# A change to a kernel

A Trainium2 kernel in raw Bass. Each change is traced through the code before it is run; then its result is given, and at the end why.

## The inputs

From the reference program:

~~~python
D_MODEL = 1024
BATCH = 1
SEQ = 512
DEPTH = 2
N_MIXERS = 2
N_A = (DEPTH + 1) // 2
N_B = DEPTH // 2
HG_EXPAND = 128
HG_HEADS = D_MODEL // 128
HG_FDIM = HG_HEADS * HG_EXPAND
HG_VDIM = D_MODEL // HG_HEADS
HG_CHUNK = 64
FOX_HEAD_DIM = 64
FOX_HEADS = D_MODEL // FOX_HEAD_DIM
FOX_BLOCK = 128
D_FF = 4 * D_MODEL
N_MOD = 6
EPS = 1e-6
kernel_name = "hybrid_hgrn2_fox_adaln_block"
_drawn_inputs = setup_inputs
def setup_inputs(seed: int = 0) -> dict:
    key = jax.random.key(seed)
    ks = jax.random.split(key, 20)
    D, F = D_MODEL, HG_FDIM
    nrm = jax.random.normal
    return {
        "x": nrm(ks[0], (BATCH, SEQ, D), jnp.float32),
        "c": nrm(ks[1], (BATCH, D), jnp.float32),
        "w_mod": nrm(ks[2], (DEPTH, D, N_MOD * D), jnp.float32) * (0.5 * D ** -0.5),
        "b_mod": nrm(ks[3], (DEPTH, N_MOD * D), jnp.float32) * 0.02,
        "norm1_w": 1.0 + 0.05 * nrm(ks[4], (DEPTH, D), jnp.float32),
        "norm2_w": 1.0 + 0.05 * nrm(ks[5], (DEPTH, D), jnp.float32),
        "hg_w_in": nrm(ks[6], (N_A, D, 2 * F + 2 * D), jnp.float32) * D ** -0.5,
        "hg_w_out": nrm(ks[7], (N_A, D, D), jnp.float32) * D ** -0.5,
        "hg_lb": 0.5 * nrm(ks[8], (DEPTH + 1, F), jnp.float32),
        "hg_gn_w": 1.0 + 0.05 * nrm(ks[9], (N_A, HG_VDIM), jnp.float32),
        "fox_w_in": nrm(ks[10], (N_B, D, 4 * D + FOX_HEADS), jnp.float32) * D ** -0.5,
        "fox_b_f": jax.random.uniform(ks[11], (N_B, FOX_HEADS), jnp.float32, 1.0, 4.0),
        "fox_qn_w": 1.0 + 0.05 * nrm(ks[12], (N_B, FOX_HEAD_DIM), jnp.float32),
        "fox_kn_w": 1.0 + 0.05 * nrm(ks[13], (N_B, FOX_HEAD_DIM), jnp.float32),
        "fox_w_out": nrm(ks[14], (N_B, D, D), jnp.float32) * D ** -0.5,
        "mlp_w1": nrm(ks[15], (DEPTH, D, D_FF), jnp.float32) * D ** -0.5,
        "mlp_w2": nrm(ks[16], (DEPTH, D_FF, D), jnp.float32) * D_FF ** -0.5,
        "final_w": 1.0 + 0.05 * nrm(ks[17], (D,), jnp.float32),
    }
def setup_inputs(seed=0):
    import zlib
    import numpy as np
    out = dict(_drawn_inputs(seed))
    spreads = {}
    factors = {'norm1_w': 3.949,
     'hg_lb': 8.0,
     'hg_gn_w': 4.854,
     'fox_qn_w': 21.494,
     'fox_kn_w': 8.0,
     'norm2_w': 4.5}
    for name, (base, spread) in spreads.items():
        noise = np.random.default_rng([zlib.crc32(name.encode()), seed]).standard_normal(out[name].shape)
        drawn = base * np.exp(spread * noise) if base else spread * noise
        out[name] = __import__('jax').numpy.asarray(drawn.astype(out[name].dtype))
    for name, factor in factors.items():
        out[name] = (out[name] * factor).astype(out[name].dtype)
    return out
~~~

## The kernel

This version passes the check below. Parts that the changes do not touch are left out, as marked.

~~~python
import numpy as np
import concourse.bass as bass
import concourse.mybir as mybir
from concourse.alu_op_type import AluOpType as ALU
from contextlib import ExitStack
F32 = mybir.dt.float32
F32R = mybir.dt.float32r
BF16 = mybir.dt.bfloat16
U8 = mybir.dt.uint8
ACT = mybir.ActivationFunctionType
AX = mybir.AxisListType
P = 128
T = 512
TT = T // P
D = 1024
# ... lines 16 to 18 left out
DH = 64
GROUPS = 4
GH = 2
FH = 4
GW = D // GROUPS
FF = 4 * D
HALF = FF // 2 // P
Q_IN, Q_OUT, Q_MLP = 0, 8, 10
LAYER_QUADS = 26
# ... lines 28 to 35 left out
def build(nc, x_t, stream, mod_rows, w_forget, params, out_t):
    keep = ExitStack()
    with keep:
        def sem(name):
            return keep.enter_context(nc.semaphore(name))
        def sb(name, shape, dt, ctx=keep):
            return ctx.enter_context(nc.sbuf_tensor(name, shape, dt))
# ... lines 43 to 53 left out
        ident = sb("ident", [P, P], F32)
        identb = sb("identb", [P, P], BF16)
        causal = sb("causal", [P, P], BF16)
        mhalf = sb("mhalf", [P, 32], F32)
        ssq = sb("ssq", [P, 64], F32)
        rst = sb("rst", [P, 64], F32)
        den = sb("den", [P, 64], F32)
        meand = sb("meand", [P, 2], F32)
# ... lines 62 to 73 stand in the diff
        modf = sb("modf", [P, 2 * KT, D], F32, head0)
        xn = sb("xn", [P, KT, T], F32, head0)
        head0.close()
        hq, hk, hf = (sb(n, [P, 2 * GH, T], F32, hg) for n in ("hq", "hk", "hf"))
        hv = sb("hv", [P, TT, T], F32, hg)
        hgate = sb("hgate", [P, GH, T], F32, hg)
# ... lines 80 to 87 left out
        mlp0.close()
        layer0.close()
        fox = ExitStack()
        h2 = [sb(n, [P, KT, T], F32R, fox) for n in ("h2hi", "h2lo")]
        qkt = [sb(n, [P, TT, GW], F32, fox) for n in ("qt", "kt")]
        qk_hi = [sb(n, [P, 2, T], F32R, fox) for n in ("qhi", "khi")]
# ... lines 94 to 100 stand in the diff
        y1 = [sb(n, [P, KT, T], F32R, fox) for n in ("y1hi", "y1lo")]
        fox.close()
        mlp1 = ExitStack()
        a1 = [sb(n, [P, HALF, T], F32R, mlp1) for n in ("a1hi", "a1lo")]
        h3 = [sb(n, [P, KT, T], F32R, mlp1) for n in ("h3hi", "h3lo")]
        mlp1.close()
        fscr = nc.dram_tensor("negf", [HEADS, T], F32).ap()
        c_bank = keep.enter_context(nc.psum_tensor("bank01", [P, 2 * T], F32))
        ps = [c_bank[:, T * i:T * i + T] for i in range(2)]
# ... lines 110 to 141 left out
        ff_r, ff_sq, ff_hi, ff_lo = (sem(n) for n in ("ff_r", "ff_sq", "ff_hi", "ff_lo"))
        f_w, f_wl, f_pe, f_ln, f_out, f_dram = (
            sem(n) for n in ("f_w", "f_wl", "f_pe", "f_ln", "f_out", "f_dram"))
        f_bc = [sem(f"f_bc{i}") for i in range(2)]
        fx_q, fx_v, fx_g = (sem(n) for n in ("fx_q", "fx_v", "fx_g"))
        fss = sem("fss")
# ... lines 148 to 156 stand in the diff
        NORM0_BANKS = ps[2:4]
        OUT_UPD, MLP_UPD, LAST_UPD = 12, 8, 10
        UPD_AT = [0, 12, 20, 30, 42, 50]
        SQ_AT = {1: 0, 2: 12, 3: 22, 4: 34}
        ADD_AT = {1: 0, 2: 9, 3: 16, 4: 25}
        SUMS_BANK = {1: (0, 6), 2: (2, 3), 3: (0, 6), 4: (2, 3)}
# ... lines 163 to 178 left out
        UNITS = FH * TT
        full = [[i] for i in range(10)] + [[10, 11], [12, 13], [14, 15]]
        HALVES = [full] * (GROUPS - 1) + [[[0], [1], [2], [3]] + [[]] * 9]
        ENDS = [[[i // 2 for i in slot if i % 2] for slot in step] for step in HALVES]
        FHALVES = [[[u] for u in range(UNITS)]] * (GROUPS - 1) + [[[0], [1], [2], [], [3]] + [[]] * (UNITS - 5)]
# ... lines 184 to 186 left out
        TURN_BANKS = [(3, 7, 6, 7)] + [(6, 4, 5, 6)] * (GROUPS - 2) + [(6, 4, 5, 5)]
        def unit(u):
            return u // (2 * TT), u // 2 % TT, u % 2
        def turns_done(s, f, w):
            return 4 * s + TURN_ORDER.index((f, w)) + 1
        def turn_of(s, u):
# ... lines 193 to 197 left out
            return (s + ahead, f, w) if s + ahead < GROUPS else None
        def turn_bank(s, f, w):
            return TURN_BANKS[s][TURN_ORDER.index((f, w))]
        def dense_of(s, b):
            if s < 0:
                return "qkv"[b // 2 - 1], b % 2, (4, 6, 1)[b // 2 - 1]
            if s == GROUPS - 1:
                return "g", b % 2, 6
# ... lines 206 to 212 stand in the diff
        def col(t, i):
            return t[:, bass.ds(i, 1)]
        def cols(t, i):
            return t[:, P * i:P * (i + 1)]
        def second_halves(t, m):
            return t.rearrange("p (b h m) -> p b h m", h=2, m=m)[:, :, 1, :]
        def ended(s, slot, ends):
            s_, slot = (s, slot - 1) if slot else (s - 1, len(ends[0]) - 1)
            return [(s_, b) for b in ends[s_][slot]] if s_ >= 0 else []
        block = keep.enter_context(nc.Block())
        @block.sync
        def _(sp):
# ... lines 225 to 272 left out
        def _(act):
# ... lines 274 to 286 left out
            def square_half(n, th, t):
# ... lines 288 to 290 left out
                square(n, upd, 0, add, t, part(th), sqb)
# ... lines 292 to 329 left out
            def hg_dense(s, b):
# ... lines 331 to 338 left out
                elif b < 4:
# ... lines 340 to 342 left out
                elif b < 6:
                    S.activation(hf[:, at, :], ps[6 + j][:, :], ACT.Sigmoid)
                    S.activation(hk[:, at, :], ps[6 + j][:, :], ACT.Sigmoid, scale=-1.0).then_inc(ev_f, 1)
                elif b == 7:
                    for i in range(2):
                        S.activation(hv[:, 2 * i:2 * i + 2, GW * (g % 2):GW * (g % 2) + GW],
                                     ps[(4 if g else 2) + i][:, :].rearrange("p (t v) -> p t v", v=GW), ACT.Copy).then_inc(ev_v, 1)
# ... lines 350 to 438 left out
            L = LAYER_QUADS
# ... lines 440 to 442 left out
            def fox_evict(s, b):
# ... lines 444 to 447 left out
                if what == "g":
                    S.activation(gs[:, j, :], ps[bank + j][:, :], ACT.Copy).then_inc(fx_g, 1)
# ... lines 450 to 461 left out
                elif what == "v" and j:
                    for i in range(2):
                        S.activation(vt[:, 2 * i:2 * i + 2, GW * (g % 2):GW * (g % 2) + GW],
                                     ps[bank + i][:, :].rearrange("p (t v) -> p t v", v=GW), ACT.Copy).then_inc(fx_v, 1)
# ... lines 466 to 468 left out
            def exponents(s, u):
                n, c = P * (unit(u)[1] + 1), UNITS * s + u
                act.wait_ge(s_ns, c + 1)
                if c >= 2:
                    act.wait_ge(s_tr, c - 1)
                S.activation(prob[:, u % 2, 0:n], scr[u % 2][:, 0:n], ACT.Exp, scale=-1.0,
                             bias=small[:, c:c + 1], accum_out=den[:, c:c + 1]).then_inc(s_p, 1)
            def gates(s):
                act.wait_ge(fx_g, 2 * s + 2)
                S.activation(gs[:, :, :], gs[:, :, :], ACT.Sigmoid).then_inc(f_gate, 1)
# ... lines 479 to 482 left out
            def y_upper(s):
                for f in range(2):
                    act.wait_ge(fy_t, 2 * s + f + 1)
                    S.activation(y1[0][:, 2 * s + f, :], (acc, sqb)[f][:, :], ACT.Copy).then_inc(fy_hi, 1)
# ... lines 487 to 490 left out
            S.activation(gs[:, 0, :], ps[0][:, :], ACT.Abs, bias=par[:, C_BF:C_BF + 1]).then_inc(ac, 1)
            act.wait_ge(ac, 1)
            S.activation(gs[:, 0, :], gs[:, 0, :], ACT.Exp, scale=-1.0).then_inc(ac, 1)
            act.wait_ge(ac, 2)
            S.activation(gs[:, 0, :], gs[:, 0, :], ACT.Ln, bias=1.0).then_inc(f_ln, 1)
            fox_evict(-1, 5)
            act.wait_ge(f_out, 1)
            act.dma_start(fscr, gs[0:HEADS, 1, :]).then_inc(f_dram, 16)
# ... lines 499 to 507 left out
            for s in range(GROUPS):
                if s + 1 < GROUPS:
                    if s >= 1:
                        act.wait_ge(s_ns, UNITS * s)
# ... lines 512 to 531 left out
        def _(pool):
            G.memset(ident[:, :], 0.0).then_inc(gp, 1)
# ... lines 534 to 540 left out
            G.tensor_copy(identb[:, :], ident[:, :]).then_inc(gp, 1)
# ... lines 542 to 570 left out
            def root(ready, ready_at, n, done, at=0):
                pool.wait_ge(ready, ready_at)
                G.tensor_tensor(rst[:, at:at + n], ssq[:, at:at + n], mhalf[:, 0:n], ALU.pow).then_inc(done, 1)
# ... lines 574 to 578 left out
            for k in range(SCALES, KT):
                pool.wait_ge(modf_in[KT + k], 16)
                G.tensor_tensor(modf[:, KT + k, :], modf[:, KT + k, :], cb[:, :], ALU.mult).then_inc(scale_mul, 1)
# ... lines 582 to 585 left out
            for s in range(GROUPS):
                p0 = 2 * (s % 2)
                for slot in range(len(ENDS[s])):
                    if 1 <= slot < SPLITS - 1:
                        m = 1 << (slot - 1)
                        shape = [P, T // (2 * m), m]
                        for j in range(GH):
# ... lines 593 to 596 left out
                            G.tensor_tensor(kv[:, :, 0, :], kv[:, :, 0, :], tv[:, :, 1, 0:1].broadcast_to(shape),
                                            ALU.mult).then_inc(kup if last else kread, 1)
                            if not last:
                                pool.wait_ge(kread, 14 * s + 2 * (slot - 1) + j + 1)
                                pool.wait_ge(qup, 18 * s + 2 * slot + j + 1)
                                G.tensor_tensor(tv[:, :, 0, 0], tv[:, :, 0, 0], tv[:, :, 1, 0],
                                                ALU.mult).then_inc(kup, 1)
# ... lines 604 to 618 left out
        def _(pe):
# ... lines 620 to 662 left out
            def sums(n, th):
# ... lines 664 to 666 left out
                for i in range(2):
                    PE.matmul(bank[:, i:i + 1], cols(acc, 2 * th + i), meand[:, 0:1], start=i == 0, stop=False,
                              skip_group_check=True)
                for i in range(2):
                    mm = PE.matmul(bank[:, i:i + 1], cols(sqb, 2 * th + i), meand[:, 0:1], start=False, stop=True,
                                   skip_group_check=True)
# ... lines 673 to 737 left out
            def hg_core(s, slot):
                p0 = 2 * (s % 2)
                for j in range(GH):
# ... lines 741 to 776 left out
                    elif slot == 10:
# ... lines 778 to 784 left out
                        for i, (a, b, lhs, rhs) in enumerate(parts):
                            mm = PE.matmul(o[:, a:b], lhs, rhs, start=i == 0, stop=i == len(parts) - 1,
                                           skip_group_check=True)
                        mm.then_inc(o_pe, 1)
                    elif slot == 11:
                        pe.wait_ge(o_ev, 2 * s + j + 1)
                        for t in range(TT):
                            mm = PE.matmul(ps[0][:, 4 * j + t:4 * j + t + 1], cols(kk, t), meand[:, 1:2],
# ... lines 793 to 795 left out
                    else:
                        pe.wait_ge(g_rst, s + 1)
                        for t in range(TT):
                            root = rst[:, 4 * j + t:4 * j + t + 1]
                            mm = PE.matmul(cols(ps[1 + 2 * j], t), root.broadcast_to([P, P]), ident[:, :],
                                           start=True, stop=True)
                        mm.then_inc(g_bc, 1)
            def w_out_begin(quad, y, first, end):
                for i in range(first, end):
                    j, k = divmod(i, EARLY)
                    if k == 0:
                        split(quad, j)
                    product(ps[4 + j][:, :], j, k, [y[0][:, k, :], y[1][:, k, :]], k == 0, False)
            def w_out(quad, y, y_done, upd0, n):
                pe.wait_ge(*y_done)
                for j in range(4):
                    for k in range(EARLY, KT):
# ... lines 813 to 816 left out
                for j in range(4):
                    pe.wait_ge(x_upd, upd0 + j + 1)
                    between = {0: {5: lambda: sums(n, 0)}, 1: {5: lambda: spread(n, 0)}}.get(j)
                    half_block(quad + 1, j, ps[4 + j], y, 1, between=between).then_inc(pe_blk, 1)
            done = 0
            for s in range(GROUPS):
                for slot, halves in enumerate(HALVES[s]):
# ... lines 824 to 826 left out
                    if s == GROUPS - 1 and HPIECES[slot]:
                        if done == 0:
                            pe.wait_ge(y_lo, EARLY)
                            pe.wait_ge(ev_g, 2 * GROUPS)
                            pe.wait_ge(ev_v, 2 * GROUPS)
                        w_out_begin(Q_OUT, y0, done, done + HPIECES[slot])
                        done += HPIECES[slot]
            def mlp(layer, h, a, n):
                base = layer * LAYER_QUADS + Q_MLP
                for half in range(2):
                    first = 0
                    if half == 0:
                        for th in range(2):
                            for pair in range(2):
                                for k in range(KT):
                                    if pair == 0:
                                        pe.wait_ge(h_lo, h_at(n, th, k))
                                    for j in (2 * pair, 2 * pair + 1):
# ... lines 845 to 850 left out
                                    if th == 0 and k == 3:
                                        (sums, spread)[pair](n, 1)
# ... lines 853 to 866 left out
                for th in range(2):
                    for j in range(4):
                        out = ps[(0, 6)[th] + j // 2]
                        between = {0: {5: lambda: sums(n, 0)}, 1: {5: lambda: spread(n, 0)}}.get(j) if th else None
                        mm = half_block(quad, j, out, a, th, k0=KT * (j % 2), first=j % 2 == 0, last=j % 2 == 1,
                                        between=between)
                        if th:
                            mm.then_inc(pe_blk, 1)
                        elif j % 2:
                            mm.then_inc(pe_half, 1)
            w_out(Q_OUT, y0, (y_lo, KT), 0, 1)
            mlp(0, h1, a0, 1)
            L = LAYER_QUADS
            def fox_half(s, i, between=None):
                b, half = i // 2, i % 2
                n, g = 4 * L + 6 + 8 * s + b, s + 1
                what, j, bank = dense_of(s, b)
                if half == 0 and s >= 0 and j == 0:
# ... lines 885 to 888 left out
                    elif what == "k":
                        pe.wait_ge(*((fx_v, 2 * g) if s else (fx_q, 4)))
                        pe.wait_ge(f_lo, turns_done(s, 1, 1))
                    elif s == GROUPS - 1:
                        pe.wait_ge(fx_v, 2 * g)
                    elif what == "g":
# ... lines 895 to 898 left out
                if what == "g":
                    half_feature(n, half, bank + j, h2, between)
                else:
                    quarter_token(n, 2 * j + half, bank, h2, between)
            def turn(s, f, w):
                bank = ps[turn_bank(s, f, w)]
                pe.wait_ge(f_nrm, 4 * s + 2 * w + 2)
                if s:
# ... lines 907 to 909 left out
                    elif (f, w) == (0, 1):
                        pe.wait_ge(fx_g, 2 * s - 1)
                    elif (f, w) == (1, 0):
                        pe.wait_ge(fx_g, 2 * s)
                    elif s < GROUPS - 1:
                        pe.wait_ge(fx_v, 2 * s + 2)
                elif f and w:
                    pe.wait_ge(f_lo, 2)
                for t in range(TT):
                    mm = PE.transpose(cols(bank, t), cols(qkt[w][:, t, :], f), ident[:, :])
                mm.then_inc(f_tr, 1)
            def scores(s, pair):
                f, i, _ = unit(2 * pair)
                c = UNITS * s + 2 * pair
                if i == 0:
                    pe.wait_ge(f_lo, max(turns_done(s, f, 0), turns_done(s, f, 1)))
                if c:
                    pe.wait_ge(s_ns, c)
                n = P * (i + 1)
                for m, (q, k) in enumerate(((qk_hi[0], qk_hi[1]), (qk_hi[0], qk_lo[1]), (qk_lo[0], qk_hi[1]))):
                    for b in range(2):
                        head = slice(DH * b, DH * b + DH)
                        PE.matmul(ps[3 * b][:, 0:n], q[head, f, P * i:P * i + P], k[head, f, 0:n],
                                  start=m == 0, stop=False, skip_group_check=True)
                for b in range(2):
                    PE.matmul(ps[3 * b][:, n - P:n], identb[:, :], causal[:, :],
# ... lines 936 to 972 stand in the diff
                    split((n + k // 4) // 4, j)
                w0 = slice(GW * (k % 4), GW * (k % 4) + GW)
                for t in (2 * th, 2 * th + 1):
                    o = ps[bank + th][:, GW * (t % 2):GW * (t % 2) + GW]
                    hh, hl = cols(h2[0][:, k, :], t), cols(h2[1][:, k, :], t)
                    PE.matmul(o, hh, whi[:, j, w0], start=k == 0 and t % 2 == 0, stop=False, skip_group_check=True)
                    PE.matmul(o, hl, whi[:, j, w0], start=False, stop=False, skip_group_check=True)
                    mm = PE.matmul(o, hh, wlo[:, j, w0], start=False, stop=k == KT - 1, skip_group_check=True)
# ... lines 981 to 983 left out
            for th in range(2):
                for k in range(KT):
                    pe.wait_ge(h_lo, h_at(2, th, k))
                    token_half(4 * L, 4, th, k)
                    wh, wl = cols(wfs[0], k), cols(wfs[1], k)
                    PE.matmul(ps[0][:, part(th)], wh, h2[0][:, k, part(th)], start=k == 0, stop=False)
                    PE.matmul(ps[0][:, part(th)], wh, h2[1][:, k, part(th)], start=False, stop=False)
                    mm = PE.matmul(ps[0][:, part(th)], wl, h2[0][:, k, part(th)], start=False, stop=k == KT - 1)
# ... lines 992 to 995 left out
                for k in range(KT):
                    token_half(4 * L + 2, 6, th, k)
# ... lines 998 to 1005 left out
            done = 0
            for s in range(GROUPS):
                for u in range(UNITS):
                    if u % 2 and u + 1 < UNITS:
                        scores(s, (u + 1) // 2)
                    elif u % 2 and s + 1 < GROUPS:
                        scores(s + 1, 0)
                    between = None
# ... lines 1014 to 1022 stand in the diff
                    for i in FHALVES[s][u] if s or u else ():
                        fox_half(s, i, between)
                    if s == GROUPS - 1 and FPIECES[u]:
                        if done == 0:
                            pe.wait_ge(fy_lo, EARLY)
                        if done <= 2 * EARLY < done + FPIECES[u]:
# ... lines 1029 to 1040 stand in the diff
            spread(4, 1)
        @block.vector
        def _(dve):
            chain = [0]
            def link(ins):
                chain[0] += 1
                ins.then_inc(dv, 1)
                dve.wait_ge(dv, chain[0])
            def eps_var(bank_cols, n, at=0):
                return V.tensor_scalar(ssq[:, at:at + n], bank_cols, EPS, None, ALU.add)
            def normed_0(k):
                return V.tensor_tensor(xn[:, k, :], x[:, k, :], NORM0_BANKS[1][:, :], ALU.mult)
# ... lines 1053 to 1059 left out
            def normed_tokens(n, th, first, end, h, shift):
                if first == 0:
                    dve.wait_ge(n_bc, norm_at(n, th))
                for k in range(first, end):
                    if KT * th + k >= 4:
                        dve.wait_ge(h_lo, h_at(n, th, k) - 4)
                    V.scalar_tensor_tensor(out=t_buf(th, k), in0=x[:, k, part(th)],
                                           scalar=gain[:, KT * n + k:KT * n + k + 1],
                                           in1=ps[SPREAD_BANK[n][th]][:, 0:TH], op0=ALU.mult, op1=ALU.mult).then_inc(h_t, 1)
# ... lines 1069 to 1074 left out
            def modulation(mq, j):
# ... lines 1076 to 1079 left out
                V.tensor_tensor_reduce(out=mring[:, s, :], in0=mring[:, s, :], in1=cb[:, :], scale=1.0, scalar=0.0,
                                       op0=ALU.mult, op1=ALU.add, accum_out=dots[:, j:j + 1]).then_inc(mod_used, 1)
# ... lines 1082 to 1087 left out
            def lower_ahead(n):
                lower(n // 4 + 1, n % 4)
            def add_bias(lo_, hi_):
                link(V.tensor_tensor(mod[:, lo_:hi_], mod[:, lo_:hi_], par[:, C_BMOD + lo_:C_BMOD + hi_], ALU.add))
            def gains(i, norm_col, scale_col):
                link(V.scalar_tensor_tensor(out=gain[:, KT * i:KT * i + KT], in0=mod[:, scale_col:scale_col + KT],
                                            scalar=1.0, in1=par[:, norm_col:norm_col + KT],
                                            op0=ALU.add, op1=ALU.mult))
# ... lines 1096 to 1100 left out
            link(V.tensor_tensor(small[:, 0:8], lb[0], lb[1], ALU.max))
            link(V.tensor_tensor(small[:, 8:16], small[:, 0:8], lb[2], ALU.max))
            for i in range(3):
                ins = V.tensor_tensor(lbc[:, KT * i:KT * i + KT], lb[i], small[:, 8:16], ALU.subtract)
            ins.then_inc(lb_mx, 1)
            V.tensor_scalar(qkw[:, :], par[:, C_QN:C_QN + 1], DH ** -0.5, None, ALU.mult)
            dve.wait_ge(lb_ex, 1)
            link(V.tensor_tensor(small[:, 0:8], lbc[:, 32:40], lbc[:, 40:48], ALU.add))
            link(V.tensor_tensor(small[:, 8:16], small[:, 0:8], lbc[:, 24:32], ALU.add))
            link(V.reciprocal(small[:, 16:24], small[:, 8:16]))
            V.tensor_tensor(lbc[:, 0:8], lbc[:, 24:32], small[:, 16:24], ALU.mult)
            link(V.tensor_tensor(lbc[:, 8:16], small[:, 0:8], small[:, 16:24], ALU.mult))
            V.tensor_scalar(small[:, 24:32], par[:, C_BMOD + SC1:C_BMOD + SC1 + KT], 1.0, None, ALU.add)
            for i in range(4):
# ... lines 1115 to 1117 left out
                b = (sqb, acc)[i % 2][:, :]
                link(V.tensor_tensor(b, x[:, 2 * i + 1, :], x[:, 2 * i + 1, :], ALU.mult))
                dve.wait_ge(sq0, i + 1)
                V.tensor_tensor(b, b, scr[i % 2][:, :], ALU.add).then_inc(add0, 1)
            def first_gain(k, total):
                return V.tensor_scalar(gain[:, k:k + 1], total, small[:, 24 + k:25 + k], par[:, C_N1 + k:C_N1 + k + 1],
                                       ALU.add, ALU.mult)
            def row_dot(m):
                dve.wait_ge(modf_in[m], 16)
                return V.tensor_tensor_reduce(out=modf[:, m, :], in0=modf[:, m, :], in1=c_bank[:, :], scale=1.0,
                                              scalar=par[:, C_BMOD + m:C_BMOD + m + 1] if m < KT else 0.0,
                                              op0=ALU.mult, op1=ALU.add, accum_out=mod[:, m:m + 1])
            dve.wait_ge(cb_in, 2)
            link(row_dot(SC1))
            first_gain(0, mod[:, SC1:SC1 + 1])
            dve.wait_ge(n_sum, 1)
            eps_var(NORM0_BANKS[0][:, 0:TT], TT).then_inc(n_var, 1)
            lower(0, 0)
            row_dot(SH1).then_inc(h_t, 1)
            link(row_dot(SC1 + 1))
# ... lines 1138 to 1145 left out
            link(row_dot(SC1 + 2))
# ... lines 1147 to 1155 left out
            def hg_dense(s, b):
                n, g, j = 6 + 8 * s + b, s + 1, b % 2
                if b in (4, 5):
# ... lines 1159 to 1161 left out
                    V.tensor_scalar(hf[:, at, :], hf[:, at, :], lbc[:, 8 + c:9 + c], lbc[:, c:c + 1],
                                    ALU.mult, ALU.add)
                    V.tensor_scalar(hk[:, at, :], hk[:, at, :], lbc[:, 8 + c:9 + c], None, ALU.mult).then_inc(kf, 1)
                if s < 0:
                    lower_ahead(n)
                elif n > 6:
                    lower_ahead(n - 1)
                modulation(n // 4, n % 4)
                if n == 31:
                    lower_ahead(31)
            def hg_core(s, slot):
                p0 = 2 * (s % 2)
                lv, m = slot, 1 << max(slot - 1, 0)
                for j in range(GH):
                    q, f = hq[:, p0 + j, :], hf[:, p0 + j, :]
                    if slot < SPLITS - 1:
# ... lines 1178 to 1180 left out
                        if lv == 0:
                            V.tensor_tensor(q, q, f, ALU.mult).then_inc(qup, 1)
                            V.tensor_tensor(ad, bank, ident[:, :].unsqueeze(1).broadcast_to([P, TT, P]),
                                            ALU.mult).then_inc(sel, 1)
# ... lines 1185 to 1187 left out
                        V.tensor_tensor(qv[:, :, 1, :], qv[:, :, 1, :],
                                        tv[:, :, 0, 0:1].broadcast_to([P, T // (2 * m), m]), ALU.mult).then_inc(qup, 1)
# ... lines 1190 to 1195 left out
                    elif slot == 10:
                        dve.wait_ge(o_ev, 2 * s + j + 1)
                        dve.wait_ge(ev_g, 2 * s + j + 1)
                        V.tensor_tensor(hgate[:, j, :], hgate[:, j, :], q, ALU.mult).then_inc(hgo, 1)
# ... lines 1200 to 1202 left out
                elif slot == 12:
                    for j in range(GH):
# ... lines 1205 to 1208 left out
                        V.scalar_tensor_tensor(out=scr[j][:, :], in0=hgate[:, j, :], scalar=par[:, C_GN:C_GN + 1],
                                               in1=ps[1 + 2 * j][:, :], op0=ALU.mult, op1=ALU.mult).then_inc(y_t, 1)
# ... lines 1211 to 1215 left out
            for s in range(GROUPS):
                for slot in range(len(ENDS[s])):
                    hg_core(s, slot)
                    for s_, b in ended(s, slot, ENDS):
                        hg_dense(s_, b)
            def update(t, bank, cols_, gate):
                V.scalar_tensor_tensor(out=x[:, t, cols_], in0=ps[bank][:, cols_], scalar=mod[:, gate + t:gate + t + 1],
                                       in1=x[:, t, cols_], op0=ALU.mult, op1=ALU.add).then_inc(x_upd, 1)
            def added(square_at, cols_):
                dve.wait_ge(x_sq, square_at)
                V.tensor_tensor(acc[:, cols_], acc[:, cols_], sqb[:, cols_], ALU.add).then_inc(x_acc, 1)
            def turnover(n, q0, gate, half0, h, shift):
# ... lines 1228 to 1230 left out
                for t in range(full_):
                    dve.wait_ge(pe_blk, 4 * q0 + per * (t + 1))
                    update(t, 4 + t % (4 // per), all_, gate)
                    for i in range(per):
                        lower_ahead(4 * q0 + per * t + i)
# ... lines 1236 to 1247 left out
                def low_of(t):
                    for i in range(per):
                        lower_ahead(4 * q0 + per * t + i)
# ... lines 1251 to 1281 left out
            def finished(th):
                dve.wait_ge(n_bc, norm_at(4, th))
                for k in range(KT):
                    V.scalar_tensor_tensor(out=x[:, k, part(th)], in0=x[:, k, part(th)],
                                           scalar=par[:, C_FIN + k:C_FIN + k + 1],
                                           in1=ps[SPREAD_BANK[4][th]][:, 0:TH], op0=ALU.mult, op1=ALU.mult).then_inc(out_t_ready, 1)
            def first_part(q0, gate, start_at):
                with dve.Fori(0, 4) as q:
                    for j in range(0, 4, 2):
                        n = q * 2 + j // 2
                        dve.wait_ge(pe_blk, (q + q0) * 4 + j + 2)
                        V.scalar_tensor_tensor(out=tile(x, n), in0=ps[4 + j // 2][:, :], scalar=col(mod, n + gate),
                                               in1=tile(x, n), op0=ALU.mult, op1=ALU.add).then_inc(x_upd, 1)
# ... lines 1295 to 1306 left out
            def mlp(layer, a, gate, half0, h, shift):
                base = layer * LAYER_QUADS + Q_MLP
                for half in range(2):
                    with dve.Fori(0, 4) as q:
                        for j in range(4):
                            n = q * 4 + (32 * layer + 16 * half + j)
                            dve.wait_ge(ff_r, n + 1)
                            V.tensor_tensor(scr[j % 2][:, :], scr[j % 2][:, :], scr[j % 2][:, :], ALU.mult).then_inc(ff_sq, 1)
# ... lines 1315 to 1328 left out
            turnover(1, Q_OUT, G1, 0, h1, SH2)
            mlp(0, a0, G2, 4, h2, 48 + SH1)
            L = LAYER_QUADS
            def sums(g, w):
                for i in range(2):
                    dve.wait_ge(fx_q, 4 * g + 2 * w + i + 1)
                    V.tensor_reduce(out=ssq[:, 16 * w + 8 * i:16 * w + 8 * i + 8],
                                    in_=(sqb, acc)[i][:, :].rearrange("p (a d) -> p a d", d=DH), axis=AX.X,
# ... lines 1337 to 1339 left out
                    V.tensor_scalar(ssq[:, at], ssq[:, at], 1.0 / DH, EPS, ALU.mult, ALU.add).then_inc(f_var, 1)
            def normed(g, w):
                for i in range(2):
                    dve.wait_ge(f_rst, 4 * g + 2 * w + i + 1)
                    v = qkt[w][:, 2 * i:2 * i + 2, :].rearrange("p t (a d) -> p (t a) d", d=DH)
                    V.tensor_tensor(v, v, rst[:, 16 * w + 8 * i:16 * w + 8 * i + 8].unsqueeze(2).broadcast_to([P, 8, DH]),
                                    ALU.mult).then_inc(f_nrm, 1)
            def scored(c):
                dve.wait_ge(s_pe, c + 1)
                if c >= 2:
                    dve.wait_ge(s_p, c - 1)
            def biased(c):
                s, u = divmod(c, UNITS)
                f, i, b = unit(u)
# ... lines 1354 to 1356 left out
                scored(c)
                V.memset(dots[:, c % 4:c % 4 + 1], 0.0)
                V.tensor_tensor_reduce(out=scr[b][:, 0:n], in0=ps[3 * b][:, 0:n],
                                       in1=fb[:, FH * (s % 2) + 2 * f + b, 0:n], scale=-1.0, scalar=3e38,
                                       op0=ALU.add, op1=ALU.min, accum_out=small[:, c:c + 1]).then_inc(s_ns, 1)
            def turned(s, u):
# ... lines 1363 to 1369 stand in the diff
                V.scalar_tensor_tensor(out=qk_lo[w][:, f, :], in0=ps[turn_bank(s, f, w)][:, :],
# ... lines 1371 to 1395 stand in the diff
            lower_ahead(4 * L)
            link(V.memset(prob[:, 0, :], 1.0))
            sums(0, 0)
            lower_ahead(4 * L + 1)
            dve.wait_ge(ac, 1)
            link(V.tensor_scalar(scr[0][:, :], ps[0][:, :], par[:, C_BF:C_BF + 1], 0.0, ALU.add, ALU.min))
            dve.wait_ge(f_ln, 1)
            link(V.tensor_tensor(scr[1][:, :], gs[:, 0, :], scr[0][:, :], ALU.subtract))
            V.tensor_tensor_scan(out=gs[:, 1, :], data0=prob[:, 0, :], data1=scr[1][:, :], initial=0.0,
                                 op0=ALU.mult, op1=ALU.add).then_inc(f_out, 1)
            normed(0, 0)
            sums(0, 1)
            lower_ahead(4 * L + 2)
            normed(0, 1)
            turned_low(0, 0, 0)
            turned_low(0, 0, 1)
# ... lines 1412 to 1417 stand in the diff
                    c = UNITS * s + u
# ... lines 1419 to 1431 stand in the diff
                        y_lower(s - 1)
                    if s + 1 < GROUPS:
                        for w in range(2):
                            if u == 5 + 4 * w:
                                sums(s + 1, w)
# ... lines 1437 to 1449 stand in the diff
            turnover(3, LAYER_QUADS + Q_OUT, 48 + G1, 6, h3, 48 + SH2)
            mlp(1, a1, 48 + G2, 10, None, None)
_INS = ("x_t", "stream", "mod_rows", "w_forget", "params")
def _laid_out(i):
    def feature_block(w, n):
        return w[:, P * n:P * n + P].reshape(KT, P, P).transpose(1, 0, 2).reshape(P, D)
    def token_blocks(w, c0):
        part = w[:, c0:c0 + GW].reshape(2, 4, P, GW).transpose(0, 2, 1, 3)
# ... lines 1458 to 1460 left out
    for layer in range(2):
# ... lines 1462 to 1464 left out
        for g in range(GROUPS):
            if g and layer == 0:
                blocks += gate_blocks(g - 1)
            if layer == 0:
                for part in (0, 1):
                    blocks += [feature_block(hg_in, 8 * part + 2 * g + j) for j in range(2)]
                blocks += token_blocks(hg_in, 2 * D + GW * g)
            else:
                for part in range(2):
                    blocks += token_blocks(fox_in, D * part + GW * g)
                if g:
                    blocks += gate_blocks(g - 1)
                blocks += token_blocks(fox_in, 2 * D + GW * g)
        blocks += gate_blocks(GROUPS - 1)
# ... lines 1479 to 1517 left out
~~~

## The check

Each version is built for the chip and then run in the instruction-level simulator with its race detector on. The run must end, and the outputs must be finite and agree with the reference within bounds. A version can fail by a data race, a semaphore race, a deadlock, NaN or inf, wrong values, a read of memory that it has not written, or a refusal by the build. The simulator fills memory that was never written with NaN and refuses most reads of bytes that still belong to an earlier tile.

## Change 1, to the kernel above

~~~diff
--- before.py
+++ after.py
@@ -62,12 +62,14 @@
         scr = [sb(f"scr{i}", [P, T], F32) for i in range(2)]
         sqb = sb("sqb", [P, T], F32)
         acc = sb("acc", [P, T], F32)
+        sb("spacer0", [P, 32], F32)
         layer0 = ExitStack()
         mring = sb("mring", [P, 2, D], F32, layer0)
         cb = sb("cb", [P, D], F32, layer0)
         masks = sb("masks", [P, MASKED, P], U8, layer0)
         lbc = sb("lbc", [P, 6 * KT], F32, layer0)
         mtmp = sb("mtmp", [P, P], F32, layer0)
+        sb("spacer1", [P, 16], F32, layer0)
         hg = ExitStack()
         h0 = [sb(n, [P, KT, T], F32R, hg) for n in ("h0hi", "h0lo")]
         head0 = ExitStack()
@@ -94,7 +96,7 @@
         qk_lo = [sb(n, [P, 2, T], F32R, fox) for n in ("qlo", "klo")]
         vt = sb("vt", [P, TT, 2 * GW], F32, fox)
         gs = sb("gs", [P, 2, T], F32, fox)
-        ot = sb("ot", [P, TT, GW], F32, fox)
+        ot = sb("ot", [P, T], F32, fox)
         prob = sb("prob", [P, 2, T], F32, fox)
         pT = sb("pT", [P, 2, T], F32, fox)
         fb = sb("fb", [P, 2 * FH, T], F32, fox)
@@ -148,9 +150,8 @@
         f_gate = sem("f_gate")
         f_var, f_rst, f_nrm, f_tr, f_te, f_lo = (
             sem(n) for n in ("f_var", "f_rst", "f_nrm", "f_tr", "f_te", "f_lo"))
-        s_pe, s_ns, s_p, s_tr, s_pt, s_pv, s_rd, s_o = (
-            sem(n) for n in ("s_pe", "s_ns", "s_p", "s_tr", "s_pt", "s_pv", "s_rd", "s_o"))
-        ot_tr = sem("ot_tr")
+        s_pe, s_ns, s_p, s_n, s_tr, s_pt, s_pv, s_o = (
+            sem(n) for n in ("s_pe", "s_ns", "s_p", "s_n", "s_tr", "s_pt", "s_pv", "s_o"))
         fy_t, fy_hi, fy_lo = (sem(n) for n in ("fy_t", "fy_hi", "fy_lo"))
         out_t_ready, out_done = sem("out_t_ready"), sem("out_done")
         TH = T // 2
@@ -206,7 +207,7 @@
             return "qkgv"[b // 2], b % 2, (4, 6, 4, 6)[b // 2]
         EARLY = KT - KT // GROUPS
         HPIECES = [0, 0, 0, 0, 2, 2, 2, 2, 2, 2, 4, 4, 4]
-        FPIECES = [0, 0, 0, 2, 0, 2, 1, 2, 1, 1, 1, 1, 1, 1, 1, 2]
+        FPIECES = [0, 0, 0, 2, 0, 2, 1, 2, 1, 2, 1, 2, 1, 2, 1, 2]
         V, S, G, PE = nc.vector, nc.scalar, nc.gpsimd, nc.tensor
         def tile(t, i):
             return t[:, bass.ds(i, 1), :].rearrange("p o n -> p (o n)")
@@ -936,37 +937,29 @@
                               start=False, stop=True, skip_group_check=True).then_inc(s_pe, 1)
             def transposes(s, u):
                 c = UNITS * s + u
-                pe.wait_ge(s_p, c + 1)
+                pe.wait_ge(s_n, c + 1)
                 if c >= 1:
                     pe.wait_ge(s_pt, c)
                 else:
                     pe.wait_ge(fx_v, 2)
-                if s and u == 1:
-                    pe.wait_ge(fy_t, 2 * s)
                 for t in range(unit(u)[1] + 1):
                     mm = PE.transpose(cols(ps[1], t), cols(prob[:, u % 2, :], t), ident[:, :])
                 mm.then_inc(s_tr, 1)
-            def values(s, u):
-                f, i, b = unit(u)
-                pe.wait_ge(s_pt, UNITS * s + u + 1)
-                if u == 0:
+            def values(s, pair):
+                f, i, _ = unit(2 * pair)
+                pe.wait_ge(s_pt, UNITS * s + 2 * pair + 2)
+                if pair == 0:
                     pe.wait_ge(fx_v, 2 * s + 2)
-                    pe.wait_ge(fy_t, 2 * s)
-                if u % (2 * TT) == 0:
-                    pe.wait_ge(s_o, 2 * s + f)
-                v0 = GW * (s % 2) + DH * (2 * f + b)
-                o0 = GW * b + DH * i
+                    if s:
+                        pe.wait_ge(fy_t, 2 * s)
+                elif pair == TT:
+                    pe.wait_ge(s_o, s + 1)
                 for t in range(i + 1):
-                    mm = PE.matmul(ps[2][:, o0:o0 + DH], cols(pT[:, u % 2, :], t),
-                                   vt[:, t, v0:v0 + DH], start=t == 0, stop=t == i, skip_group_check=True)
+                    for b in range(2):
+                        v0 = GW * (s % 2) + DH * (2 * f + b)
+                        mm = PE.matmul(ps[2][DH * b:DH * b + DH, P * i:P * i + P], vt[:, t, v0:v0 + DH],
+                                       cols(pT[:, b, :], t), start=t == 0, stop=t == i, skip_group_check=True)
                 mm.then_inc(s_pv, 1)
-            def turn_o(s, units_done):
-                pe.wait_ge(s_o, 2 * s + 2)
-                pe.wait_ge(s_pt, units_done)
-                for f in range(2):
-                    for t in range(TT):
-                        mm = PE.transpose(cols(ps[2 - f], t), cols(ot[:, t, :], f), ident[:, :])
-                    mm.then_inc(ot_tr, 1)
             def token_half(n, bank, th, k):
                 j = (n + k // 4) % 4
                 if th == 0 and k % 4 == 0:
@@ -1014,9 +1007,6 @@
                     if turn_of(s, u):
                         def between():
                             turn(*turn_of(s, u))
-                    elif s and u == 0:
-                        def between():
-                            turn_o(s - 1, UNITS * s + 1)
                     if s == u == 0:
                         fox_half(0, 0, between)
                     transposes(s, u)
@@ -1029,12 +1019,9 @@
                             pe.wait_ge(fx_g, 2 * GROUPS)
                         w_out_begin(L + Q_OUT, y1, done, done + FPIECES[u])
                         done += FPIECES[u]
-                    if u >= 1:
-                        values(s, u - 1)
-                values(s, UNITS - 1)
-            w_out_begin(L + Q_OUT, y1, done, done + 4)
-            turn_o(GROUPS - 1, UNITS * GROUPS)
-            w_out_begin(L + Q_OUT, y1, done + 4, 4 * EARLY)
+                    if u % 2:
+                        values(s, u // 2)
+            w_out_begin(L + Q_OUT, y1, done, 4 * EARLY)
             w_out(L + Q_OUT, y1, (fy_lo, KT), UPD_AT[3], 3)
             mlp(1, h3, a1, 3)
             sums(4, 1)
@@ -1363,7 +1350,7 @@
                 n, c = P * (unit(u)[1] + 1), UNITS * s + u
                 dve.wait_ge(s_tr, c + 1)
                 if c >= 2:
-                    dve.wait_ge(s_pv, c - 1)
+                    dve.wait_ge(s_pv, c // 2)
                 V.tensor_copy(pT[:, u % 2, 0:n], ps[1][:, 0:n]).then_inc(s_pt, 1)
             def turned_low(s, f, w):
                 dve.wait_ge(f_te, turns_done(s, f, w))
@@ -1371,25 +1358,22 @@
                                        scalar=(qkw[:, 0:1], par[:, C_KN:C_KN + 1])[w],
                                        in1=qk_hi[w][:, f, :].bitcast(F32), op0=ALU.mult,
                                        op1=ALU.subtract).then_inc(f_lo, 1)
-            def heads_out(s, f):
-                c = UNITS * s + 2 * TT * f
-                over = rst[:, 32 + 8 * f:40 + 8 * f]
-                dve.wait_ge(s_pv, c + 2 * TT)
-                V.reciprocal(over, den[:, c:c + 2 * TT]).then_inc(s_rd, 1)
-                dve.wait_ge(s_rd, 2 * s + f + 1)
-                if s and f == 0:
-                    dve.wait_ge(ot_tr, 2 * s)
-                for b in range(2):
-                    ins = V.tensor_tensor(ot[:, :, P * f + DH * b:P * f + DH * b + DH],
-                                          ps[2][:, GW * b:GW * b + GW].rearrange("p (t d) -> p t d", d=DH),
-                                          over.rearrange("p (t b) -> p t b", b=2)[:, :, b:b + 1].broadcast_to([P, TT, DH]),
-                                          ALU.mult)
-                ins.then_inc(s_o, 1)
+            def scaled(c):
+                u = c % UNITS
+                n = P * (unit(u)[1] + 1)
+                over = rst[:, 32 + u:33 + u]
+                dve.wait_ge(s_p, c + 1)
+                link(V.reciprocal(over, den[:, c:c + 1]))
+                V.tensor_scalar(prob[:, u % 2, 0:n], prob[:, u % 2, 0:n], over, None, ALU.mult).then_inc(s_n, 1)
+            def half_out(s):
+                dve.wait_ge(s_pv, UNITS // 2 * s + TT)
+                V.tensor_copy(ot[:, :], ps[2][:, :]).then_inc(s_o, 1)
             def gated(s):
+                dve.wait_ge(f_gate, s + 1)
                 for f in range(2):
-                    dve.wait_ge(ot_tr, 2 * s + f + 1)
-                    dve.wait_ge(f_gate, s + 1)
-                    V.tensor_tensor((acc, sqb)[f][:, :], ps[2 - f][:, :], gs[:, f, :], ALU.mult).then_inc(fy_t, 1)
+                    if f:
+                        dve.wait_ge(s_pv, UNITS // 2 * s + 2 * TT)
+                    V.tensor_tensor((acc, sqb)[f][:, :], (ot, ps[2])[f][:, :], gs[:, f, :], ALU.mult).then_inc(fy_t, 1)
             def y_lower(s):
                 for f in range(2):
                     half_y(2 * s + f, (acc, sqb)[f], fy_hi, fy_lo, y1)
@@ -1412,6 +1396,7 @@
             lower_ahead(4 * L + 3)
             biased(0)
             biased(1)
+            scaled(0)
             lower_ahead(4 * L + 4)
             for s in range(GROUPS):
                 for u in range(UNITS):
@@ -1419,13 +1404,12 @@
                     ahead = u % 2 and c + 1 < UNITS * GROUPS
                     if ahead:
                         biased(c + 1)
-                    if u == 2 * TT + 1:
-                        heads_out(s, 0)
-                    if s and u == 0:
-                        heads_out(s - 1, 1)
+                    if u % 2 == 0:
+                        scaled(c + 1)
                     turned(s, u)
                     if ahead:
                         biased(c + 2)
+                        scaled(c + 1)
                     if s and u == 0:
                         gated(s - 1)
                     if s and u == 1:
@@ -1437,13 +1421,14 @@
                             if u == 7 + 4 * w:
                                 normed(s + 1, w)
                     for s_, b in ended(s, u, FENDS):
-                        n = 4 * L + 6 + 8 * s_ + b
-                        lower_ahead(n - 1)
-                        if n == 4 * L + 31:
-                            lower_ahead(n)
+                        if s < GROUPS - 1 or b == 0:
+                            lower_ahead(4 * L + 6 + 8 * s_ + b - 1)
+                    if s == GROUPS - 1 and u in (2 * TT - 2, 2 * TT):
+                        lower_ahead(4 * L + 30 + u // 2 - TT + 1)
                     if turn_of(s, u):
                         turned_low(*turn_of(s, u))
-            heads_out(GROUPS - 1, 1)
+                    if u == 2 * TT:
+                        half_out(s)
             gated(GROUPS - 1)
             y_lower(GROUPS - 1)
             dve.wait_ge(fy_lo, KT)
~~~

### Trace

1. Hunks in order.
   - Two dummy SBUF tensors, `spacer0` (128 B per partition, kept) and `spacer1` (64 B, in `layer0`).
   - `ot` goes from `[P, TT, GW]` to `[P, T]`, half the bytes.
   - Semaphore `s_n` added; `s_rd` and `ot_tr` removed.
   - `FPIECES` reshaped.
   - PE: `transposes` waits on `s_n`; `values` works per pair and writes `ps[2]` feature-major; `turn_o` and its calls removed.
   - DVE: `turned` waits `s_pv` at `c // 2`; `heads_out` is replaced by `scaled` and `half_out`; `gated` reads `ot` or `ps[2]`.
   - DVE main loop: `scaled` calls added, the `lower_ahead` calls under `ended` rewritten, `half_out` placed at u = 8.

2. Space. Spacers add 192 B; `ot` shrinks by 2048 B within `fox`. Growth is small. `spacer0` holds no data and nothing reads it.

3. Matmul shape in `values`. `lhsT` is `vt[:, t, v0:v0 + DH]` (K=128, M=64), `rhs` is `cols(pT[:, b, :], t)` (K=128, N=128), output is `ps[2][64b:64b+64, 128i:128i+128]`. The result is head dim by query, with head 2f+b on partitions 64b onward, which is feature block f. Can the b groups clear each other, being interleaved with `start=t == 0`? The Trainium skill's PSUM page says the zero region is the bank times the written quadrants; b=0 covers quadrants 0-1 and b=1 covers 2-3, so they do not. A later i clears only bits, and the earlier columns are complete by then.

4. `pT` reuse. `turned` for c=2 waits `s_pv` >= 1, pair 0; c=3 also 1; c=17 waits 8, pairs 0..7 of group 0. Each pair increments `s_pv` once, so both buffers are free. `values(s, pair)` waits `s_pt` >= 16s+2·pair+2, both units copied. These close.

5. `scaled` coverage. `scaled(0)` runs before the loop. Then u=0: c+1=1; u=1: 2; u=2: 3; u=14 in the last group: 63; u=15 there is not `ahead`. All 64 occur once, in order, so `s_n` >= c+1 means unit c is scaled. Unit c's `prob` buffer is rewritten by `exponents(c+2)`, which waits `s_tr` >= c+1. The reciprocal is linked before its use as a scalar, and `rst` columns 32..47 lie outside the 0..31 that the fox roots use.

6. Could `scaled(c+1)` ahead of `turned(c)` block? It needs `s_p` >= c+2. `exponents(c+1)` needs `s_ns` >= c+2 (for even c, `biased(c+1)` ran in the previous odd trip) and `s_tr` >= c (met, since `turned(c-1)` passed). The ACT main loop is left out, so its position among the evictions is not shown; no blockage follows from printed lines.

7. `ps[2]` handover. `half_out(s)` at u=8 waits `s_pv` >= 8s+4; PE has issued pair 3 at u=7. `values(s, 4)` at u=9 waits `s_o` >= s+1. `gated(s-1)` at u=0 waits `s_pv` >= 8s, and `values(s, 0)` waits `fy_t` >= 2s. The `ot` read by `gated` comes after many linked DVE instructions. No overwrite is possible.

8. `FPIECES` sums to 2+2+1+2+1+2+1+2+1+2+1+2 = 19. `EARLY` is 6, so 24 pieces exist and the tail call does 19..23. Index 18 starts j=3 at u=15. The total is consistent.

9. The `lower_ahead` calls. Are the same blocks lowered? From `FHALVES`, groups 0..2 put half u in slot u, so block b ends in slot 2b+1, and `ended` yields it one trip later; b=7 (slot 15) is yielded at the next group's u=0 as `(s-1, 7)`. Old calls, relative to 4L: group 0 gives 5..12, group 1 gives 13..20, group 2 gives 21..28, group 3 gives 29, then 30 and 31 together. That is contiguous, following the earlier 0..4.

10. New calls: `if s < GROUPS - 1 or b == 0`. At s=1, u=0 the yield is (0,7), s<3, so 12 is issued. At s=2, u=0 it is (1,7), giving 20. At s=3, u=0 the yield is (2,7): `s < 3` is false and `b == 0` is false, so 6+16+7-1 = 28 is not issued. The test uses `s`, not `s_`. At u=2 the yield (3,0) gives 29. At u=5 (3,1) is skipped on purpose.

11. Is 28 supplied elsewhere? The new line runs at u=6: 30+3-4+1 = 30, and at u=8: 30+4-4+1 = 31. `turnover(3, L+Q_OUT, ...)` starts at 4(L+8) = 4L+32. Nothing issues 4L+28. The definition of `FENDS` is left out, but the old loop through the same `ended` needed (2,7) to reach 28.

12. Effect. `lower_ahead(4L+28)` is `lower(L+8, 0)`: the low part of the first block of quad L+Q_OUT, the layer's output projection. PE uses it in `w_out_begin(L + Q_OUT, ...)`, whose first piece calls `split(quad, 0)` at s=3, u=3. The bodies of `lower` and `split` and the weight DMA waits are left out, but later blocks are addressed by index and the low parts need a DVE-to-PE increment. One increment is missing for the rest of the run, so a counted wait for the last block, or a reload waiting for all four lowers of the quad, can never be met. A stale low weight read before that is possible, but the missing count stays missing.

13. Weighing. The new arithmetic and its buffer handovers hold. The certain fault is the lost `lower_ahead(4L+28)` at s=3, u=0. The forecast is that PE, the weight stream and DVE end up waiting on a count that is one short, a deadlock. Stale weights or a race reported first are less likely alternatives.

Verdict before the run: it deadlocks (chance of passing: 4 in 100).

### Result

The version deadlocked.

~~~text
DeadlockException: Deadlock detected!
simulate(): machine quiescent with 50 timeline(s) still parked — deadlock:
  core 0 I-11306: parked on SemWait { wait: SyncWait { sync_type: semaphore, id: 211, ant_name: Some("s_pv"), wait_mode: sem_ge_imm, wait_value: Some(32), wait_reg: None }, receive_overhead_ns: 7 }
  core 0 I-11809: parked on SemWait { wait: SyncWait { sync_type: semaphore, id: 105, ant_name: Some("w_lo"), wait_mode: sem_ge_reg, wait_value: None, wait_reg: Some("SP_tmp_360") }, receive_overhead_ns: 0 }
  core 0 I-1598: parked on SemWait { wait: SyncWait { sync_type: semaphore, id: 213, ant_name: Some("fy_t"), wait_mode: sem_ge_imm, wait_value: Some(8), wait_reg: None }, receive_overhead_ns: 8 }
  core 0 I-2443: parked on SemWait { wait: SyncWait { sync_type: semaphore, id: 153, ant_name: Some("n_var"), wait_mode: sem_ge_imm, wait_value: Some(6), wait_reg: None }, receive_overhead_ns: 35 }
[cut]
~~~

## Trying a fix

Step 10 found it: `s < GROUPS - 1` drops the yield (2, 7). Its missing lowering likely stops PE's last early split at s = 3, u = 15, before `values(3, 7)`; hence `gated(3)` waits for `s_pv` 32 and `fy_t` 8 never comes. The test has to use `s_`.

~~~diff
--- before.py
+++ after.py
@@ -1422,5 +1422,5 @@
                                 normed(s + 1, w)
                     for s_, b in ended(s, u, FENDS):
-                        if s < GROUPS - 1 or b == 0:
+                        if s_ < GROUPS - 1 or b == 0:
                             lower_ahead(4 * L + 6 + 8 * s_ + b - 1)
                     if s == GROUPS - 1 and u in (2 * TT - 2, 2 * TT):
~~~

With `s_`, the yield (2, 7) issues 4L+28 at s = 3, u = 0; 29 follows at u = 2, and 30 and 31 at u = 6 and u = 8. Each argument from 4L to 4L+31 then comes once, in order, ahead of the PE pieces that split its block. No semaphore or space changes. The failing run reached the last `gated`, so the new handovers ran nearly to the end of the group; wrong values or a race in the tail remain possible. Chance of passing: 90 in 100.

The patched version passed the check.

The passing run confirms that testing `s_` supplies the missing lowering and that the new handovers hold in the simulator; the patched version was not run on a chip. The patch cures the fault and gives up no overlap and no part of the change. That the stop was in `split` at u = 15 rested on left-out lines, and the first try says "likely". The explicit calls for 30 and 31 need no mending.

## Why change 1 failed

The rule comes from the code: a counted wait needs every increment that it counts, and each low part has to be made before its use. Before the change, every pair that `ended` yielded gave its call without a filter, so the one-trip lag of (2, 7) into the last group did no harm.

No checker rule is involved, so a chip would hang too (not run). Before that, the pieces of j = 0 could use stale low weights, since the count from the call for 29 could pass their wait (likely, not run).

The trace in hindsight. Steps 10 and 11 decided it: (2, 7) fails the new test, and the added calls give only 30 and 31. Recounted: `FPIECES` sums to 19, of which 17 come before u = 15, and with `EARLY` at 6 piece 18 opens j = 3 there.

Step 12 rested on the left-out bodies of `lower` and `split`, and step 10 on the left-out `FENDS`. The messages fit both. Step 6's doubt about the unseen ACT order is settled, as far as this check goes, by the patched version, which keeps those calls. The stale weight read of step 12 was not reported; the patched version issues 28 in order and lacks it.

To carry over. When a filter is added around calls driven by a list that lags the loop, enumerate the yielded pairs at each trip where the filter can skip one, above all the first trips of a group, and confirm that every index is still issued, in order and before its use. A test on the loop's group also judges pairs that belong to the group before.
